# A change to a kernel

A Trainium2 kernel in Tile. Each change is traced through the code before it is run; then its result is given, and at the end why.

## The inputs

From the reference program:

~~~python
D_MODEL = 1024
BATCH = 1
SEQ = 256
DEPTH = 2
MIX_WIDTH = D_MODEL
M_HEADS = 4
M_HEAD_DIM = (MIX_WIDTH // 2) // M_HEADS
M_WIDTH = M_HEADS * M_HEAD_DIM
A_HEADS = 8
A_HEAD_DIM = (MIX_WIDTH - M_WIDTH) // A_HEADS
A_WIDTH = A_HEADS * A_HEAD_DIM
D_FF = 4 * D_MODEL
CONV_WIDTH = 5
M_CHUNK = 64
DILATED_PATTERNS = ((128, 1), (512, 4), (2048, 16))
BAND_BLOCK = 64
ROPE_THETA = 10000.0
NORM_EPS = 1e-6
NEG_INF = -1e30
IN_SPLITS = (M_WIDTH, M_WIDTH, M_WIDTH, M_WIDTH, 2 * M_HEADS, 2 * M_HEADS, A_WIDTH, A_WIDTH, A_WIDTH)
IN_WIDTH = 4 * M_WIDTH + 4 * M_HEADS + 3 * A_WIDTH
N_MIXERS = 2
POOL_WINDOWS = (2, 4, 8, 16)
POOL_GROUPS = len(POOL_WINDOWS)
POOL_GROUP_DIM = D_MODEL // POOL_GROUPS
N_HEADS = 16
N_KV_GROUPS = 4
HEADS_PER_GROUP = N_HEADS // N_KV_GROUPS
HEAD_DIM = D_MODEL // N_HEADS
Q_DIM = N_HEADS * HEAD_DIM
KV_DIM = N_KV_GROUPS * HEAD_DIM
N_BRANCHES = 3
IN_PROJ_DIM = Q_DIM + 2 * N_BRANCHES * KV_DIM + N_BRANCHES * N_HEADS
CMP_STRIDE = 16
def setup_inputs(seed=0):
    out = dict(first_inputs(seed))
    for name, value in second_inputs(seed + 1).items():
        if name != "x":
            out[name + "_2"] = value
    return out
def setup_inputs(seed=0):
    import zlib
    import numpy as np
    out = dict(_drawn_inputs(seed))
    spreads = {}
    factors = {'gate_i_b': 8.0,
     'head_norm_g': 3.848,
     'nsa_pe_k_2': 8.0,
     'nsa_w1_k_2': 3.085,
     'nsa_w2_k_2': 3.171,
     'nsa_pe_v_2': 3.909}
    for name, (base, spread) in spreads.items():
        noise = np.random.default_rng([zlib.crc32(name.encode()), seed]).standard_normal(out[name].shape)
        drawn = base * np.exp(spread * noise) if base else spread * noise
        out[name] = __import__('jax').numpy.asarray(drawn.astype(out[name].dtype))
    for name, factor in factors.items():
        out[name] = (out[name] * factor).astype(out[name].dtype)
    return out
~~~

## The kernel

This version passes the check below. Parts that the changes do not touch are left out, as marked.

~~~python
import math
from contextlib import ExitStack
import numpy as np
import concourse.bass as bass
import concourse.tile as tile
from concourse import mybir
from concourse.bass import ds
F32 = mybir.dt.float32
F32R = mybir.dt.float32r
BF16 = mybir.dt.bfloat16
I32 = mybir.dt.int32
AF = mybir.ActivationFunctionType
OP = mybir.AluOpType
AX = mybir.AxisListType
T, D = 256, 1024
KT = D // 128
# ... lines 17 to 20 left out
FE = 3584
FF2 = 2816
NE = 8
def _pack(parts):
    off, cols, n = {}, [], 0
    for name, a in parts:
        a = np.asarray(a, np.float32)
        full = np.zeros((128, a.shape[1]), np.float32)
        full[:a.shape[0]] = a
        off[name] = (n, a.shape[0], a.shape[1])
        cols.append(full)
        n += a.shape[1]
    return np.ascontiguousarray(np.concatenate(cols, 1)), off
def _rope_tables(pos):
    half = 32
    inv = np.power(np.float32(10000.0), -np.arange(half, dtype=np.float32) / np.float32(half)).astype(np.float32)
    ang = np.asarray(pos, np.float32)[:, None] * inv[None, :]
# ... lines 38 to 41 left out
def _consts():
# ... lines 43 to 51 left out
    two = lambda m: m.reshape(2, 128, -1).transpose(1, 0, 2).reshape(128, -1)
# ... lines 53 to 60 left out
    c1 = _pack([("perm", perm), ("cos", cos), ("sin", sin), ("lc", two(lc)),
                ("capf", capf), ("capb", capb)])
    c0 = _pack([("sel_li", sel_li), ("sel_lf", sel_lf)])
    A = np.zeros((4, T, T))
    for g, w in enumerate(POOL_W):
# ... lines 66 to 74 left out
    cv = np.full((T, 32), -NEG)
# ... lines 76 to 82 left out
    c3 = _pack([("perm", perm), ("cos", cos), ("sin", sin), ("ccos", ccos), ("csin", csin),
                ("diag", diag), ("cv", two(cv)), ("av", av.reshape(2, 128).T),
                ("dup", dup.reshape(128, -1))])
    su = (i[:, None] < i[None, :]).astype(np.float32)
    tri = (np.arange(8)[None, :] < np.arange(8)[:, None]).astype(np.float32)
# ... lines 88 to 94 stand in the diff
IDENT, (C0, O0), (C1, O1), (C2, O2), (C3, O3), (C4, O4) = _consts()
class Ctx:
    pass
def wide(pool, n, size, dt=F32, **kw):
    return pool.tile([128, size // 4], dt, **kw)[:, :n]
def bc(ap, n):
    return ap[..., None].to_broadcast(list(ap.shape) + [n])
def wload(K, src, kt, n, cut=1):
    raw = K.spare.pop(K.loads)() if K.loads in K.spare else K.raw.tile([128, 2048], F32, name="raw", tag="raw")
    K.loads += 1
    v = raw[:, :kt * n].rearrange("p (k n) -> p k n", k=kt)
    for q in range(0, kt, kt // cut):
        o = slice(q, q + kt // cut)
        with behind(K, K.line):
            last = K.nc.sync.dma_start(v[:, o, :], src[:, o, :])
    K.line = [last] if K.line else []
    return v
def wsplit(K, v, kt, n, perm=None, cut=1):
    nc = K.nc
    hi = K.hl.tile([128, 2048], F32R, name="whi", tag="whi")[:, :kt * n].rearrange("p (k n) -> p k n", k=kt)
    lo = K.hl.tile([128, 2048], F32R, name="wlo", tag="wlo")[:, :kt * n].rearrange("p (k n) -> p k n", k=kt)
    part = [slice(q, q + kt // cut) for q in range(0, kt, kt // cut)]
    for d, (h, l) in [(v[:, q], (hi[:, q], lo[:, q])) for q in part] if perm is None else [
            (v[:, k], (perm(hi[:, k]), perm(lo[:, k]))) for k in range(kt)]:
        if perm is not None:
            d = d.rearrange("p (a i d) -> p a i d", a=2, d=64)
        with behind(K, list(K.hold) + K.hold_at.pop(K.loads - 1, [])):
            nc.scalar.activation(h, d, AF.Copy)
            K.lo.tensor_tensor(l, d, h.bitcast(F32), op=OP.subtract)
    return hi, lo
def behind(K, hold=None):
    es = ExitStack()
# ... lines 127 to 132 stand in the diff
        self.per = per
        self.parts = []
        for k0 in range(0, kt, per):
            q = min(per, kt - k0)
            self.parts.append(wsplit(K, wload(K, src[:, k0:k0 + q, :], q, n, cut), q, n, perm, cut))
# ... lines 138 to 143 stand in the diff
    nc.tensor.matmul(ps, l[0], r[0], start=start, stop=False)
    nc.tensor.matmul(ps, l[0], r[1], start=False, stop=False)
    nc.tensor.matmul(ps, l[1], r[0], start=False, stop=stop)
def bank(K, tag):
    return K.ps.tile([128, 512], F32, name=tag, tag=tag, bufs=K.banks[tag])
def any_bank(K):
    K.flip = not K.flip
    return bank(K, "mm" if K.flip else "mx")
def evac_hl(K, dst_hi, dst_lo, ps):
    return (K.nc.scalar.activation(dst_hi, ps, AF.Copy),
            K.nc.vector.tensor_tensor(dst_lo, ps, dst_hi.bitcast(F32), op=OP.subtract))
def transpose_hl(K, xT, src, t, nk, k0=0):
    for q in range(0, nk, 4):
        n = min(4, nk - q)
        ps = any_bank(K).rearrange("p (a b) -> p a b", a=4)
        for j in range(n):
            K.nc.tensor.transpose(ps[:, j, :], src[:, (q + j) * 128:(q + j + 1) * 128], K.ident)
        last = evac_hl(K, xT[:, k0 + q:k0 + q + n, 0, t * 128:(t + 1) * 128],
                       xT[:, k0 + q:k0 + q + n, 1, t * 128:(t + 1) * 128], ps[:, :n, :])
    return last
def inv_sqrt(K, out, in_):
    n = in_.shape[1]
    return K.nc.gpsimd.tensor_tensor(out, in_, K.mhalf[:in_.shape[0], 0:1].to_broadcast([in_.shape[0], n]), op=OP.pow)
def row_bc(K, pool, src, n, name=None, tag=None, tile=None):
    t = pool.tile([128, n], F32, name=name, tag=tag or name) if tile is None else tile
    with K.tc.high_priority():
        K.nc.sync.dma_start(t, src[None, :].to_broadcast([128, n]))
    return t
def rms_factor(K, x, fill=None):
# ... lines 173 to 175 left out
    for h in range(2):
        if fill is not None:
            fill(h)
        K.last = [nc.scalar.activation(junk, x[:, h * 512:(h + 1) * 512], AF.Square, accum_out=ss[:, h:h + 1])]
    nc.vector.tensor_tensor(ss[:, 2:3], ss[:, 0:1], ss[:, 1:2], op=OP.add)
    nc.vector.tensor_scalar(ss[:, 2:3], ss[:, 2:3], 1.0 / D, 1e-6, op0=OP.mult, op1=OP.add)
    K.last.append(inv_sqrt(K, ss[:, 3:4], ss[:, 2:3]))
    return ss[:, 3:4]
def rms_scale(K, x, r, g, out):
    for h in range(2):
        o = slice(h * 512, (h + 1) * 512)
        last = K.nc.vector.scalar_tensor_tensor(out[:, o], x[:, o], r, g[:, o], op0=OP.mult, op1=OP.mult)
    return last
def layer_norm(K, pool, x, g, b, out, fill=None, done=None, hold=()):
# ... lines 190 to 192 left out
    with K.tc.high_priority():
        for h in range(2):
            if fill is not None:
# ... lines 196 to 202 left out
        for h in range(2):
            o = slice(h * 512, (h + 1) * 512)
            last = nc.vector.scalar_tensor_tensor(out[:, o], out[:, o], mv[:, 3:4], b[:, o], op0=OP.mult, op1=OP.add)
            if done is not None:
                done(h)
    return last
def out_rows(K, wo, yT, k0, nk, x, scale=None, ws=None, tiles=(0, 1)):
    ws = ws or [W(K, wo[:, q:q + 2, :], 2, 1024) for q in range(k0, k0 + nk, 2)]
    for t in tiles:
        for h in range(2):
            ps = bank(K, "mm")
            for n, w in enumerate(ws):
                gemm_tm(K, ps, w, h * 512, 512, yT, t, nk=2, k0=k0 + 2 * n, first=n == 0, last=n == len(ws) - 1)
            o = x[:, t, h * 512:(h + 1) * 512]
            if scale is None:
# ... lines 218 to 220 left out
class Halves:
    def __init__(self, pool, name):
        self.h = [pool.tile([128, KT // 2, 2, T], F32R, name=f"{name}{q}", tag=f"{name}{q}") for q in range(2)]
    def __getitem__(self, at):
        p, k, *rest = at
        a, b = (k.start, k.stop) if isinstance(k, slice) else (k, k)
        q = a // (KT // 2)
        a, b = a - q * (KT // 2), b - q * (KT // 2)
        return self.h[q][(p, slice(a, b) if isinstance(k, slice) else a, *rest)]
# ... lines 230 to 235 left out
def gemm_cm(K, ps, w, c0, m, xT, nk=KT):
    for k in range(nk):
        mm3(K.nc, ps, w(k, c0, c0 + m), chan(xT, k), k == 0, k == nk - 1)
def gemm_tm(K, ps, w, c0, n, xT, t, nk=KT, k0=0, first=True, last=True):
    for k in range(nk):
        mm3(K.nc, ps, tok(xT, k0 + k, t), w(k, c0, c0 + n), first and k == 0, last and k == nk - 1)
def residual(K, x, acc, t, scale):
    def fill(h):
        o = x[:, t, h * 512:(h + 1) * 512]
        K.nc.vector.scalar_tensor_tensor(o, o, scale, acc[t][h], op0=OP.mult, op1=OP.add)
    return fill
def acc_banks(K):
    return [[bank(K, "acc") for _ in range(2)] for _ in range(2)]
def down_chunk(K, acc, w, hT, nk, first, last, tiles=(0, 1)):
    for t in tiles:
        for h in range(2):
            gemm_tm(K, acc[t][h], w, h * 512, 512, hT, t, nk=nk, first=first, last=last)
def rope_cm(K, pool, ps, cos, sin, perm, out, name="rp", scale=1.0, tag="mm"):
    nc = K.nc
    n = ps.shape[1]
    if tag is None:
        sw = pool.tile([128, n], F32, name=name + "r", tag=name + "r", bufs=2)
        for q in range(4):
            nc.scalar.activation(sw[32 * q:32 * q + 32], ps[32 * (q ^ 1):32 * (q ^ 1) + 32], AF.Copy, scale=scale)
        nc.vector.scalar_tensor_tensor(out, ps, scale, cos, op0=OP.mult, op1=OP.mult)
# ... lines 261 to 264 left out
    nc.scalar.activation(raw, ps, AF.Copy, scale=scale)
# ... lines 266 to 276 left out
def dilated_half(K, pool, cst, qT, kT, v, yT, hq):
# ... lines 278 to 282 left out
    for hh in range(4):
        h = hq * 4 + hh
        pb = 64 * (h % 2)
        ps = bank(K, "acc")
        pt = ps.rearrange("p (j i) -> p j i", j=2)
# ... lines 288 to 294 left out
        for t in range(2):
            for j in range(2):
                nc.tensor.transpose(pt[:, j, t * 128:(t + 1) * 128], sm[:, t, j * 128:(j + 1) * 128], K.ident)
        if hh % 2:
            nc.vector.tensor_copy(pT, pt)
        else:
            nc.scalar.activation(pT, pt, AF.Copy)
# ... lines 302 to 310 left out
def rows_T(K, yT, src, nk, k0, tiles=(0, 1)):
    ps = bank(K, "mx")[:, :nk * 256].rearrange("p (k i) -> p k i", k=nk)
# ... lines 313 to 321 left out
    nc.scalar.activation(y, out, AF.Copy, scale=taps(2))
# ... lines 323 to 330 left out
def gate_rows(K, pool, cst, gT, S):
    nc = K.nc
    ps = bank(K, "acc").rearrange("p (a b) -> p a b", a=2)
# ... lines 334 to 336 left out
    gb = pool.tile([128, 4, 256], F32, name="gb", tag="qb")
# ... lines 338 to 340 left out
    LI, LF, FC, G, EN, TMP, TMP2, M = range(8)
    R = lambda q: gm if q == M else (ga if q < 4 else gb)[:36, q % 4, :]
# ... lines 343 to 347 left out
    nc.scalar.activation(R(TMP), R(TMP), AF.Exp, scale=-1.0)
    nc.scalar.activation(R(TMP), R(TMP), AF.Ln, bias=1.0)
    nc.vector.tensor_scalar(R(LF), R(TMP2), 0.0, None, op0=OP.min)
    nc.vector.tensor_tensor(R(LF), R(LF), R(TMP), op=OP.subtract)
# ... lines 352 to 354 left out
        nc.vector.tensor_tensor_scan(v(R(FC)), v(one), v(R(LF)), 0.0, op0=OP.mult, op1=OP.add)
    nc.vector.tensor_tensor(R(G), R(LI), R(FC), op=OP.subtract)
# ... lines 357 to 360 left out
    nc.vector.tensor_tensor(R(TMP), R(FC), R(M), op=OP.add)
    nc.scalar.activation(R(EN), R(TMP), AF.Exp, scale=-1.0)
    nc.vector.tensor_scalar(R(EN), R(EN), math.sqrt(128.0), None, op0=OP.mult)
    nc.vector.tensor_scalar(gm, gm, -1.0, None, op0=OP.mult)
    pt = bank(K, "acc")[:, :144].rearrange("p (q t c) -> p q t c", q=2, t=2)
    for q, src in enumerate((G, EN)):
# ... lines 367 to 371 left out
def mlstm_head(K, pool, cst, qT, kT, v1, gs, S, yT, h):
# ... lines 373 to 398 left out
    for t in range(2):
# ... lines 400 to 406 left out
        dn = pool.tile([128, 2], F32, name="dn", bufs=4)
# ... lines 408 to 424 left out
def hybrid_layer(K, x, L, A, cst, prm, n2g, gbias, rs, wv, late, pool2, ahead):
# ... lines 426 to 451 left out
        ps = bank(K, "mm")[:16, :256]
        gemm_cm(K, ps, wg, 0, 16, xT)
        gT = pool.tile([16, 256], F32, name="gT")
        nc.scalar.activation(gT, ps, AF.Identity, bias=gbias[:, L:L + 1])
        S = Ctx()
        gate_rows(K, pool, cst, gT, S)
        K.hold = []
# ... lines 459 to 502 left out
    junk = pool.tile([128, D], F32, name="sq")
# ... lines 504 to 508 left out
        ps = bank(K, "acc").rearrange("p (k i) -> p k i", k=2)
# ... lines 510 to 524 left out
    acc = acc_banks(K)
    NF = 8
    def up(f):
        w = w0 if f == 0 else W(K, wu[:, :, f * 512:(f + 1) * 512], KT, 512)
        K.hold = K.hold if f == 0 else []
        hT = pool.tile([128, 4, 2, T], F32R, name="hT", bufs=2)
# ... lines 531 to 543 left out
    hT = up(0)
    for f in range(NF - 1):
        nx = up(f + 1)
        down(f, hT)(0, 1)
        hT = nx
    last, rs = down(NF - 1, hT), []
    ahead = ahead(pool)
# ... lines 551 to 559 left out
    P = Ctx()
# ... lines 561 to 565 left out
    P.w = wsplit(K, raw, KT, 256)
    P.fg = row_bc(K, pool, A["final_g"], D, "fg")
    pc = pool.tile([128, C2.shape[1]], F32, name="poolc")
    nc.sync.dma_start(pc, A["c2"])
    P.amat = pc.rearrange("p (s g t) -> p s g t", s=2, g=4)
    P.g = row_bc(K, pool, A["ln_g_2"][0, 0], D, "lng")
    P.b = row_bc(K, pool, A["ln_b_2"][0, 0], D, "lnb")
# ... lines 573 to 581 left out
    ps = [any_bank(K).rearrange("p (q t) -> p q t", q=2) for _ in range(4)]
# ... lines 583 to 587 left out
    K.hold = []
# ... lines 589 to 601 left out
def ffn_layer(K, x, A, hold):
    nc = K.nc
    with ExitStack() as es:
# ... lines 605 to 610 left out
        K.lo = nc.gpsimd
        for c, K.hold in zip((0, FF2), hold):
            w.append(W(K, wg[:, :, c:c + 256], KT, 256))
        K.lo = nc.vector
# ... lines 615 to 619 left out
        acc = acc_banks(K)
        NF = FF2 // 256
        def first():
            hT = pool.tile([128, 2, 2, T], F32R, name="hT", bufs=3)
            sg = pool.tile([128, 512], F32, name="sg", bufs=2)
# ... lines 625 to 632 left out
        def up(f):
            w1 = W(K, wg[:, :, f * 256:(f + 1) * 256], KT, 256)
            w2 = W(K, wg[:, :, FF2 + f * 256:FF2 + (f + 1) * 256], KT, 256)
            hT = pool.tile([128, 2, 2, T], F32R, name="hT", bufs=3)
# ... lines 637 to 640 left out
            sg = pool.tile([128, 512], F32, name="sg", bufs=2)
# ... lines 642 to 650 left out
        hT = first()
        for f in range(NF - 3):
            nx = up(f + 1)
            down(f, hT)(0, 1)
            hT = nx
        hT = [hT, up(NF - 2), up(NF - 1)]
        last = [down(NF - 3 + n, hT[n]) for n in range(3)]
        last[0](0, 1)
        K.hold = []
# ... lines 660 to 665 left out
def causal_group(K, pool, diag, q, k, v, po, tiles):
    nc = K.nc
    ls = pool.tile([128, 2, 4], F32, name="nls", bufs=4)
    c0, c1 = 128 * tiles[0], 384 if tiles[-1] else 128
    for i in range(4):
        ps = pt = bank(K, "acc")
# ... lines 672 to 690 left out
def gated(K, pool, yg, po, r, first, tiles=(0, 1)):
# ... lines 692 to 694 left out
        K.nc.vector.tensor_tensor(yg, po, bc(r, 64), op=OP.mult)
        return
    tmp = pool.tile([128, 2, 4, 64], F32, name="ntmp", bufs=2)[:, s]
    K.nc.vector.tensor_tensor(tmp, po, bc(r, 64), op=OP.mult)
    K.nc.vector.tensor_tensor(yg, yg, tmp, op=OP.add)
def compressed_pair(K, pool, cst, qT, gp, kcb, vcb, gcol, yg, first):
    nc = K.nc
    ps = bank(K, "acc").rearrange("p (t a i n) -> p t a i n", t=2, a=2, i=4)
# ... lines 703 to 717 left out
    pt = bank(K, "acc")
# ... lines 719 to 731 left out
def nsa_layer(K, x, A, route):
    nc = K.nc
    with ExitStack() as es:
# ... lines 735 to 747 left out
        hold, K.hold = K.hold, []
# ... lines 749 to 818 left out
        def compressed():
# ... lines 820 to 829 left out
            for q in range(2):
                s = slice(64 * q, 64 * q + 64)
# ... lines 832 to 837 left out
        def causal(g, yg, first, tiles=(0, 1), branches=(0, 1)):
            gp, a = divmod(g, 2)
            s = slice(64 * a, 64 * a + 64)
            tt = slice(tiles[0], tiles[-1] + 1)
            for n in branches:
                po = bank(K, "mx").rearrange("p (t i d) -> p t i d", t=2, i=4)
                ls = causal_group(K, pool, diag, lambda i: qT[s, gp, i, :], kT[n][s, gp, :], vv[n][:, :, g, :], po, tiles)
                nc.vector.reciprocal(ls[:, tt], ls[:, tt])
                nc.vector.tensor_tensor(ls[:, tt], ls[:, tt], gcol[:, tt, 4 * g:4 * g + 4, 1 + n], op=OP.mult)
                gated(K, pool, yg, po, ls, first and n == branches[0], tiles)
        def project(g, yg, w=None, tiles=(0, 1)):
            yf = yg.rearrange("p t i d -> p t (i d)")
            yT = yTs[g % 2]
            rows_T(K, yT, [yf[:, t, :] for t in range(2)], 2, 0, tiles)
            out_rows(K, wo[:, 2 * g:2 * g + 2, :], yT, 0, 2, x, ALPHA if g == 0 else None, w and [w], tiles)
# ... lines 853 to 855 left out
        wkv.append(W(K, w_in[:, :, 2048:2560], KT, 512))
        K.hold = []
# ... lines 858 to 872 left out
        row_bc(K, pool, A["ln_g_2"][1, 0], D, tile=lg)
        row_bc(K, pool, A["ln_b_2"][1, 0], D, tile=lb)
# ... lines 875 to 885 left out
class Scratch:
    def __init__(self, tile):
        self.tile, self.at = tile, 0
    def __call__(self, *shape):
        n = int(np.prod(shape))
        v = self.tile[:, self.at:self.at + n]
        self.at += n
        if len(shape) == 1:
            return v
        names = "abcd"[:len(shape)]
        return v.rearrange(f"p ({' '.join(names)}) -> p {' '.join(names)}", **dict(zip(names[1:], shape[1:])))
class Route:
    def __init__(self, K, A):
        nc = K.nc
        self.K, self.off, n = K, {}, C4.shape[1]
        self.sc = sc = Scratch(K.xTp.tile([128, KT * T], F32, name="route", tag="xT0"))
        self.xT = K.xTp.tile([128, KT, T], F32, name="rxT", tag="xT1")
        ct, self.w = sc(n), sc(KT, 8)
        nc.sync.dma_start(ct, A["c4"])
        K.line = [nc.sync.dma_start(self.w, A["router"])]
        self.cst = lambda q: ct[:O4[q][1], O4[q][0]:O4[q][0] + O4[q][2]]
        onsu = K.xp.tile([128, 256], F32R, name="onsu", tag="junk")
        self.on, self.su = onsu[:, :128], onsu[:, 128:]
        nc.scalar.activation(self.on, self.cst("su"), AF.Identity, scale=0.0, bias=1.0)
        nc.scalar.activation(self.su, self.cst("su"), AF.Copy)
        self.Q, self.lg, self.rk = sc(6, 8), sc(2, 8), sc(2, 8)
        nc.gpsimd.tensor_copy(self.Q[:, 0, :], self.cst("i8"))
        self.msk = K.xp.tile([128, 2, 8], F32R, name="msk", tag="msk")
    def choose(self, x, t):
        K, nc, sc, w, xT, lg, rk, Q = self.K, self.K.nc, self.sc, self.w, self.xT, self.lg, self.rk, self.Q
        for q in range(2):
# ... lines 917 to 921 left out
            nc.scalar.activation(o, ps, AF.Copy)
        ps = bank(K, "acc")[:, :8]
# ... lines 924 to 941 left out
    def place(self, t):
        K, nc, Q, m = self.K, self.K.nc, self.Q, self.msk
        pr = bank(K, "acc")[:, :8]
# ... lines 945 to 948 left out
        if t:
            pl = bank(K, "acc")[:, :8]
# ... lines 951 to 954 left out
def route_order(K, pool, S):
# ... lines 956 to 980 left out
    nc.vector.tensor_tensor(ge, ge, cst("tri").rearrange("p (a b) -> p a b", a=8), op=OP.mult)
    nc.vector.tensor_tensor(gt, gt, ge, op=OP.add)
    pos = sc(8)
# ... lines 984 to 990 stand in the diff
    ri = pool.tile([1, 17], I32, name="ri")
    nc.vector.tensor_copy(ri[:, 0:16], R[0:1, 0:2, :].rearrange("p a b -> p (a b)"))
    ov = sc(9)[0:1]
    nc.vector.tensor_tensor(ov[:, 0:8], R[0:1, 1, :], cst("lim")[0:1, :], op=OP.is_gt)
    nc.vector.tensor_reduce(ov[:, 8:9], ov[:, 0:8], axis=AX.X, op=OP.max)
    nc.vector.tensor_copy(ri[:, 16:17], ov[:, 8:9])
    cw = pool.tile([128, 8, 2, 2], F32R, name="cw")
    for t in range(2):
        nc.vector.tensor_copy(cw[:, :, t, 0], R[:, 4 + t, :])
        nc.vector.tensor_tensor(cw[:, :, t, 1], R[:, 4 + t, :], cw[:, :, t, 0].bitcast(F32), op=OP.subtract)
    return R, ri, cw
# ... lines 1002 to 1007 stand in the diff
def buffer(K, pool, name, i, shape, dt, bufs):
    b = K.boxes.get(name)
    return b[i % len(b)] if b else pool.tile(shape, dt, name=name, bufs=bufs)
def select(K, pool, R, p, tl, tiles=(0, 1)):
    nc = K.nc
# ... lines 1013 to 1019 stand in the diff
                                R[:, 2 + t, p:p + 1], op0=OP.add, op1=OP.is_equal)
    if 1 in tiles:
        K.last = nc.vector.tensor_copy(tl.Pr, tl.P)
def gather(K, pool, x, R, cw, p, tl, n):
    gather_x(K, pool, x, R, p, tl, n)
    gather_w(K, pool, cw, p, tl, n)
def gather_x(K, pool, x, R, p, tl, n, between=None):
# ... lines 1027 to 1034 stand in the diff
        steps = [(k, t) for k in range(KT) for t in range(2)]
    else:
        select(K, pool, R, p, tl, [0])
        K.hold_at[K.loads + 2] = [K.last]
        steps = [(k, t) for t in range(2) for k in range(KT)]
    ps = {}
    hold = []
    for k, t in steps:
        if between is not None and (k, t) == (4, 0):
            hold = [between()]
            select(K, pool, R, p, tl, [1])
        if t == 0 and k % 4 == 0:
            ps[k] = bank(K, "mm")[:, :4 * m].rearrange("p (a b) -> p a b", a=4)
        k0 = k - k % 4
        with behind(K, hold):
            nc.tensor.matmul(ps[k0][:, k % 4, :], x[:, t, k * 128:(k + 1) * 128], tl.P[:, t, :m],
                             start=t == 0 and (between is None or k % 4 == 0),
# ... lines 1052 to 1058 stand in the diff
    tl.xg = xg
def gather_w(K, pool, cw, p, tl, n):
    nc = K.nc
    dbl = 2 if n == 0 else 1
    Pr = tl.Pr
    pp = bank(K, "mm")
    for t in range(2):
        nc.tensor.matmul(pp[:, t * 128:(t + 1) * 128], Pr[:, t, :], K.identr, start=True, stop=True)
# ... lines 1067 to 1073 stand in the diff
    nc = K.nc
    if tl.kind == "h":
        nc.tensor.matmul(ps, x[:, 0, :], w[0], start=start, stop=False)
# ... lines 1077 to 1090 stand in the diff
    def begin(E):
        if E.static is None:
            with behind(K, K.line):
# ... lines 1094 to 1145 stand in the diff
                    for k in range(4):
                        prod(K, tl, ps, tl.hT[f][:, k], w(k, h * 512, (h + 1) * 512), k == 0, k == 3)
                    if f == 0:
                        nc.vector.tensor_copy(tl.acc[h], ps)
                    else:
                        nc.vector.tensor_tensor(tl.acc[h], ps, tl.acc[h], op=OP.add)
                continue
            if f == 0:
                tl.acc = [bank(K, "acc") for _ in range(2)]
            for k in range(4):
                for h in range(2):
                    prod(K, tl, tl.acc[h], tl.hT[f][:, k], w(k, h * 512, (h + 1) * 512),
                         f == 0 and k == 0, f == NF - 1 and k == 3)
    def finish(E, f):
        tl, = E.tiles
        for h in range(2):
            w = W(K, E.dn[:, f * 4:f * 4 + 4, h * 512:(h + 1) * 512], 4, 512, cut=2 + 2 * h)
            for k in range(4):
                prod(K, tl, tl.acc[h], tl.hT[f][:, k], w(k, 0, 512), False, k == 3)
# ... lines 1165 to 1170 stand in the diff
            nc.scalar.activation(a[:, o], tl.acc[h], AF.Copy, scale=tl.cs)
            nc.vector.scalar_tensor_tensor(b[:, o], tl.acc[h], tl.cs, a[:, o].bitcast(F32),
# ... lines 1173 to 1178 stand in the diff
                o = slice(h * 512, (h + 1) * 512)
                ps = bank(K, "mm")
                nc.tensor.matmul(ps, tl.PT[:, t * 128:(t + 1) * 128], a[:, o], start=True, stop=False)
                nc.tensor.matmul(ps, tl.PT[:, t * 128:(t + 1) * 128], b[:, o], start=False, stop=True)
                nc.vector.tensor_tensor(y[:, t, o], ps, y[:, t, o], op=OP.add)
    def settle():
        if late:
            combine(late.pop(0))
        if late:
            weigh(late[0])
    steps = [(E, f) for E in experts for f in range(NF)]
    late, begun = [], set()
    N = len(steps)
    for i in range(N + 2):
        for E, f in steps[i:i + 3]:
# ... lines 1194 to 1196 left out
        if i < N:
            E, f = steps[i]
            if f == 0:
                for n in range(1, len(E.tiles)):
# ... lines 1201 to 1203 left out
        if hook is not None:
            hook(i)
# ... lines 1206 to 1211 left out
        if i >= 2:
# ... lines 1213 to 1217 left out
            if f == NF - 1:
                while late:
                    settle()
                late = list(E.tiles)
                weigh(late[0])
            yield E, f
    while late:
        settle()
def moe_layer(K, x, A, out, ps1, S):
# ... lines 1227 to 1233 stand in the diff
        H = lambda s0: (s0, "h")
        NF = FE // 512
        with K.tc.tile_pool(name="exp", reuse_waits="tile", bufs=1) as ep:
            ps1.close()
# ... lines 1238 to 1250 stand in the diff
            nc.vector.tensor_copy(K.identr, K.ident)
# ... lines 1252 to 1288 stand in the diff
            g = row_bc(K, fp, A["ln_g_2"][1, 1], D, "lng")
            b = row_bc(K, fp, A["ln_b_2"][1, 1], D, "lnb")
            o = fp.tile([128, 2, D], F32, name="o")
            hold = []
            for t in range(2):
                def store(h):
                    c = slice(h * 512, (h + 1) * 512)
                    nc.sync.dma_start(out[0, t * 128:(t + 1) * 128, c], o[:, t, c])
                hold = [layer_norm(K, fp, y[:, t, :], g, b, o[:, t, :], None, store, hold)]
def build(tc, A, out, stage=None):
    nc = tc.nc
    K = Ctx()
    K.lo = nc.vector
    K.tc, K.nc, K.hold, K.hold_at, K.spare, K.loads, K.line, K.boxes = tc, nc, [], {}, {}, 0, [], {}
    with ExitStack() as es:
        K.cons = es.enter_context(tc.tile_pool(name="cons", reuse_waits="tile", bufs=1))
        K.xp = es.enter_context(tc.tile_pool(name="xp", reuse_waits="tile", bufs=1))
        K.raw = es.enter_context(tc.tile_pool(name="raw", reuse_waits="tile", bufs=5))
        K.hl = es.enter_context(tc.tile_pool(name="hl", reuse_waits="tile", bufs=4))
        dense = es.enter_context(ExitStack())
        K.xTp = dense.enter_context(tc.tile_pool(name="xT", reuse_waits="tile", bufs=1))
# ... lines 1310 to 1316 stand in the diff
        ps1 = es.enter_context(ExitStack())
        K.ps = ps1.enter_context(tc.tile_pool(name="ps", reuse_waits="tile", bufs=4, space=bass.MemoryType.PSUM))
        x = K.xp.tile([128, 2, D], F32, name="x", tag="x")
# ... lines 1320 to 1324 left out
        with ExitStack() as ms:
            mlp = lambda: ms.enter_context(tc.tile_pool(name="mlp", reuse_waits="tile", bufs=1))
            if stage in (None, "hyb"):
                cp = ms.enter_context(tc.tile_pool(name="c1", reuse_waits="tile", bufs=1))
                ct = cp.tile([128, C1.shape[1]], F32, name="c1")
                cst = lambda n: (sel if n in O0 else ct)[:(O0 | O1)[n][1], (O0 | O1)[n][0]:(O0 | O1)[n][0] + (O0 | O1)[n][2]]
# ... lines 1331 to 1337 stand in the diff
                    nc.sync.dma_start(sel, A["c0"])
                    nc.sync.dma_start(ct, A["c1"])
                    nc.sync.dma_start(n2g, A["n2g"])
                    nc.vector.tensor_scalar(prm, prm, 0.5, None, op0=OP.mult)
                with ExitStack() as m0:
                    rs, wv = hybrid_layer(K, x, 0, A, cst, prm, n2g, gb, rs, None, consts,
                                          lambda: m0.enter_context(tc.tile_pool(name="mlp0", reuse_waits="tile", bufs=1)),
                                          lambda pool: first_weights(K, A, 1) if stage is None else None)
                if stage is None:
                    pools = []
                    mlp1 = lambda: pools.append(mlp()) or pools[0]
                    rs, ahead = hybrid_layer(K, x, 1, A, cst, prm, n2g, gb, rs, wv, lambda: None, mlp1,
                                             lambda pool: pool_ahead(K, A, pool))
                    scaled = pool_mix(K, x, rs, ahead, pools[0])
            elif stage == "pool":
# ... lines 1353 to 1357 left out
        if stage in (None, "nsa"):
            x, S = nsa_layer(K, x, A, stage is None)
        if stage in (None, "moe"):
            if S is None:
                S = Route(K, A)
                for t in range(2):
                    S.choose(x, t)
            moe_layer(K, x, A, out, ps1, S)
        else:
# ... lines 1367 to 1373 stand in the diff
    a["conv"] = f(np.asarray(inputs["conv_w"]).reshape(2 * 5 * 8, 128).T)
    a["n2g"] = f(np.asarray(inputs["norm2_g"]).reshape(16, 128).T)
# ... lines 1376 to 1381 stand in the diff
def kernel(**inputs):
    import concourse.bacc as bacc
    from concourse.bass_utils import run_bass_kernel_spmd
    nc = bacc.Bacc("TRN2", target_bir_lowering=False, num_devices=1)
    arrays, A = {}, {}
    for name, a in arrays_of(inputs).items():
        arrays[f"in_{name}_dram"] = a
        A[name] = nc.dram_tensor(f"in_{name}_dram", a.shape, mybir.dt.from_np(a.dtype), kind="ExternalInput").ap()
    out = nc.dram_tensor("out_0_dram", (1, T, D), F32, kind="ExternalOutput").ap()
# ... lines 1391 to 1394 left out
~~~

## The check

Each version is built for the chip and then run in the instruction-level simulator with its race detector on. The run must end, and the outputs must be finite and agree with the reference within bounds. A version can fail by a data race, a semaphore race, a deadlock, NaN or inf, wrong values, a read of memory that it has not written, or a refusal by the build. The simulator fills memory that was never written with NaN and refuses most reads of bytes that still belong to an earlier tile. Tile gives a tile its slot at its first write; tiles of one tag take their slots in the order in which the code first writes them, while other ready work may be reordered; a deadlock over slots is found when the kernel is built.

## Change 1, to the kernel above

~~~diff
--- before.py
+++ after.py
@@ -88,7 +88,7 @@
     c4 = _pack([("su", su[:128, :128]), ("iota", np.tile(i[:128], (128, 1))),
                 ("tri", np.tile(tri.reshape(1, 64), (128, 1))),
                 ("first", np.tile([1000.0] + [0.0] * 7, (128, 1))),
-                ("lim", np.array([[128.0, 192, 128, 256, 256, 64, 256, 256]])),
+                ("lim", np.array([[128.0, 192, 128, 256, 256, 64, 32, 256]])),
                 ("i8", np.tile(np.arange(8), (128, 1))),
                 ("i8p", np.tile(np.repeat(np.arange(8), 8), (128, 1)))])
     return ident.astype(np.float32), c0, c1, c2, c3, c4
@@ -127,6 +127,12 @@
     for ins in K.hold if hold is None else hold:
         es.enter_context(K.tc.issue_after(ins.ins))
     return es
+class Raw:
+    def __init__(self, K, src, kt, n):
+        self.per = min(kt, 2048 // n)
+        self.parts = [wload(K, src[:, k:k + self.per, :], self.per, n) for k in range(0, kt, self.per)]
+    def __call__(self, k, c0, c1):
+        return self.parts[k // self.per][:, k % self.per, c0:c1]
 class W:
     def __init__(self, K, src, kt, n, perm=None, per=None, cut=1):
         per = per or min(kt, 2048 // n)
@@ -138,6 +144,17 @@
     def __call__(self, k, c0, c1):
         hi, lo = self.parts[k // self.per]
         return hi[:, k % self.per, c0:c1], lo[:, k % self.per, c0:c1]
+class Packed:
+    def __init__(self, ap, per, k0=0, k1=None, n=slice(None)):
+        self.ap, self.per, self.k0, self.n = ap, per, k0, n
+    def __getitem__(self, at):
+        _, k, n = at
+        n = self.n if n == slice(None) else n
+        b, o = divmod(self.k0 + k.start, self.per)
+        q = k.stop - k.start
+        if o + q > self.per:
+            return Packed(self.ap, self.per, self.k0 + k.start, None, n)
+        return self.ap[b][:, o:o + q, n]
 def rows_kt(src):
     return src.rearrange("(k p) n -> p k n", p=128)
 def mm3(nc, ps, l, r, start, stop):
@@ -984,7 +1001,7 @@
     nc.vector.tensor_reduce(pos, gt, axis=AX.X, op=OP.add)
     nc.vector.tensor_tensor(ge, pos[:, None, :].to_broadcast([128, 8, 8]),
                             cst("i8p").rearrange("p (a b) -> p a b", a=8), op=OP.is_equal)
-    R = wide(pool, 48, 192 + 448, name="R").rearrange("p (a b) -> p a b", a=6)
+    R = wide(pool, 48, 192 + 64, name="R").rearrange("p (a b) -> p a b", a=6)
     for q in range(6):
         nc.vector.tensor_tensor(gt, ge, Q[:, q:q + 1, :].to_broadcast([128, 8, 8]), op=OP.mult)
         nc.vector.tensor_reduce(R[:, q, :], gt, axis=AX.X, op=OP.add)
@@ -1002,6 +1019,8 @@
 class Tile:
     def __init__(self, s0, kind):
         self.s0, self.kind = s0, kind
+        self.m = {"f": 128, "h": 64, "s": 64, "q": 32}[kind]
+        self.full = kind in "sq"
         self.xg, self.P, self.sb, self.sg, self.hT = None, None, False, {}, {}
     def take(self, o):
         self.xg, self.PT, self.cs = o.xg, o.PT, o.cs
@@ -1013,7 +1032,7 @@
     if tl.P is None:
         tl.P = pool.tile([128, 2, 128], F32, name="P", bufs=2)
         tl.Pr = pool.tile([128, 2, 128], F32R, name="Pr", bufs=2)
-    m = 64 if tl.kind == "h" else 128
+    m = tl.m
     src = K.iota[:, None, :m].to_broadcast([128, 128 // m, m])
     for t in tiles:
         K.last = nc.vector.tensor_scalar(tl.P[:, t, :].rearrange("p (a b) -> p a b", b=m), src, float(tl.s0),
@@ -1027,8 +1046,8 @@
     half = tl.kind == "h"
     dbl = 2 if n == 0 else 1
     nc = K.nc
-    m = 64 if half else 128
-    xg = buffer(K, pool, f"xg{n}", 0, [128, KT, m // 64, 128], F32R, dbl)
+    m = tl.m
+    xg = buffer(K, pool, f"xg{n}", 0, *([[128, KT, m], F32] if tl.full else [[128, KT, m // 64, 128], F32R]), dbl)
     if between is None:
         if tl.P is None:
             select(K, pool, R, p, tl)
@@ -1052,7 +1071,9 @@
                              stop=t == 1 and (between is None or k % 4 == 3))
         if t == 0 or k % 4 < 3:
             continue
-        if half:
+        if tl.full:
+            nc.scalar.activation(xg[:, k0:k0 + 4, :], ps[k0], AF.Copy)
+        elif half:
             evac_hl(K, xg[:, k0:k0 + 4, 0, 0:64], xg[:, k0:k0 + 4, 0, 64:128], ps[k0])
         else:
             evac_hl(K, xg[:, k0:k0 + 4, 0, :], xg[:, k0:k0 + 4, 1, :], ps[k0])
@@ -1067,7 +1088,8 @@
     for t in range(2):
         nc.tensor.matmul(pp[:, 256:258], Pr[:, t, :], cw[:, p, t, :], start=t == 0, stop=t == 1)
     tl.PT = pool.tile([128, 256], F32R, name=f"PT{n}", bufs=dbl)
-    tl.cs = K.csp.tile([128, 1], F32, name=f"cs{n}", bufs=dbl)
+    K.flip8 = (K.flip8 + 1) % 8
+    tl.cs = K.cs[:, K.flip8:K.flip8 + 1]
     nc.scalar.activation(tl.PT, pp[:, 0:256], AF.Copy)
     nc.vector.tensor_reduce(tl.cs, pp[:, 256:258], axis=AX.X, op=OP.add)
 def prod(K, tl, ps, x, w, start, stop):
@@ -1077,14 +1099,21 @@
         nc.tensor.matmul(ps, x[:, 0, :], w[1], start=False, stop=stop)
     else:
         mm3(nc, ps, (x[:, 0, :], x[:, 1, :]), w, start, stop)
-def fold(K, a, ps):
+def prod_full(K, tl, ps, c, x, w, start, stop):
+    K.nc.tensor.matmul(ps[tl.m * c:tl.m * c + tl.m], x, w, start=start, stop=stop)
+def fold(K, pool, a, ps, m=64):
     K.nc.scalar.activation(a, ps[64:128, :], AF.Copy)
     K.nc.vector.tensor_tensor(a, ps[0:64, :], a, op=OP.add)
-    return a
+    if m == 32:
+        b = pool.tile([32, 512], F32, name="fq")
+        K.nc.scalar.activation(b, a[32:64], AF.Copy)
+        K.nc.vector.tensor_tensor(a[0:32], a[0:32], b, op=OP.add)
+    return a[:m]
 class Expert:
-    def __init__(self, p, tiles, n0=0):
-        self.p, self.tiles, self.n0 = p, [Tile(*t) for t in tiles], n0
+    def __init__(self, p, tiles):
+        self.p, self.tiles = p, [Tile(*t) for t in tiles]
         self.static = 0 if p == 0 else None
+        self.full = self.tiles[0].full
 def run_experts(K, pool, A, x, R, ri, cw, y, experts, hook=None, last=False):
     nc = K.nc
     NF = FE // 512
@@ -1094,52 +1123,75 @@
                 e = nc.sync.value_load(ri[0:1, E.p:E.p + 1], min_val=0, max_val=NE - 1)
         else:
             e = E.static
-        E.gu = A["moe_w_gu_2"][0][ds(e, 1), :, :].rearrange("o (k p) n -> p (o k) n", p=128)
-        E.dn = A["moe_w_down_2"][0][ds(e, 1), :, :].rearrange("o (k p) n -> p (o k) n", p=128)
+        gu = A["moe_gu"][ds(e, 1)].rearrange("o c q p (k n) -> (o c) q p k n", k=4)
+        E.gu = [Packed(gu[c], 4) for c in range(2 * NF)]
+        E.dn = Packed(A["moe_dn"][ds(e, 1)].rearrange("o b p (k n) -> (o b) p k n", k=2), 2)
         for n, tl in enumerate(E.tiles):
-            tl.n = E.n0 + n
+            tl.n, tl.g = (f"l{E.p}", "l") if tl.full else (n, n)
         enter(E, 0)
     def enter(E, n):
         if E.tiles[n].xg is None:
             gather(K, pool, x, R, cw, E.p, E.tiles[n], E.tiles[n].n)
     def up1(E, f):
-        w = W(K, E.gu[:, :, f * 512:(f + 1) * 512], KT, 512)
+        w = (Raw if E.full else W)(K, E.gu[f], KT, 512)
         for tl in E.tiles:
             ps = bank(K, "mm")
             for k in range(KT):
-                prod(K, tl, ps, tl.xg[:, k], w(k, 0, 512), k == 0, k == KT - 1)
-            m = 64 if tl.kind == "h" else 128
-            a = buffer(K, pool, f"sg{tl.n}", E.p * NF + f, [128, 512], F32, 2)
-            nc.scalar.activation(a[:m], fold(K, a[:64], ps) if m == 64 else ps, AF.Silu)
+                if tl.full:
+                    G = 128 // tl.m
+                    prod_full(K, tl, ps, k % G, tl.xg[:, k], w(k, 0, 512), k < G, k >= KT - G)
+                else:
+                    prod(K, tl, ps, tl.xg[:, k], w(k, 0, 512), k == 0, k == KT - 1)
+            a = buffer(K, pool, f"sg{tl.g}", E.p * NF + f, [128, 512], F32, 2)
+            nc.scalar.activation(a[:tl.m], fold(K, pool, a[:64], ps, tl.m) if tl.m < 128 else ps, AF.Silu)
             tl.sg[f] = a
     def up2(E, f):
-        w = W(K, E.gu[:, :, FE + f * 512:FE + (f + 1) * 512], KT, 512)
+        w = (Raw if E.full else W)(K, E.gu[NF + f], KT, 512)
         for tl in E.tiles:
             ps = bank(K, "mm")
             for k in range(KT):
-                prod(K, tl, ps, tl.xg[:, k], w(k, 0, 512), k == 0, k == KT - 1)
-            m = 64 if tl.kind == "h" else 128
-            u = ps if m == 128 else fold(K, pool.tile([64, 512], F32, name="fu"), ps)
+                if tl.full:
+                    G = 128 // tl.m
+                    prod_full(K, tl, ps, k % G, tl.xg[:, k], w(k, 0, 512), k < G, k >= KT - G)
+                else:
+                    prod(K, tl, ps, tl.xg[:, k], w(k, 0, 512), k == 0, k == KT - 1)
+            m = tl.m
+            u = ps if m == 128 else fold(K, pool, pool.tile([64, 512], F32, name="fu"), ps, m)
             nc.vector.tensor_tensor(tl.sg[f][:m], u, tl.sg[f][:m], op=OP.mult)
     def mid(E, f):
         for tl in E.tiles:
             sg = tl.sg[f]
-            m = 64 if tl.kind == "h" else 128
-            h = buffer(K, pool, f"hT{tl.n}", E.p * NF + f, [128, 4, m // 64, 128], F32R, 2)
+            m = tl.m
+            h = buffer(K, pool, f"hT{tl.g}", E.p * NF + f,
+                       *([[128, 4, m], F32] if tl.full else [[128, 4, m // 64, 128], F32R]), 2)
             pt = bank(K, "mm")[:, :4 * m].rearrange("p (a b) -> p a b", a=4)
             for j in range(4):
                 nc.tensor.transpose(pt[:, j, :], sg[:m, j * 128:(j + 1) * 128], K.ident[:m, :m])
-            if m == 64:
+            if tl.full:
+                nc.vector.tensor_copy(h, pt)
+            elif m == 64:
                 evac_hl(K, h[:, :, 0, 0:64], h[:, :, 0, 64:128], pt)
             else:
                 evac_hl(K, h[:, :, 0, :], h[:, :, 1, :], pt)
             tl.hT[f] = h
     def down(E, f):
-        w = W(K, E.dn[:, f * 4:f * 4 + 4, :], 4, 1024)
+        w = (Raw if E.full else W)(K, E.dn[:, f * 4:f * 4 + 4, :], 4, 1024)
         for tl in E.tiles:
+            if tl.full:
+                if f == 0:
+                    tl.acc = [bank(K, "acc") for _ in range(2)]
+                for k in range(4):
+                    for h in range(2):
+                        if tl.m == 32:
+                            prod_full(K, tl, tl.acc[h], 2 * (k % 2) + (h ^ (k // 2)), tl.hT[f][:, k],
+                                      w(k, h * 512, (h + 1) * 512), f == 0, f == NF - 1)
+                        else:
+                            prod_full(K, tl, tl.acc[h], h ^ (k % 2), tl.hT[f][:, k],
+                                      w(k, h * 512, (h + 1) * 512), f == 0 and k < 2, f == NF - 1 and k >= 2)
+                continue
             if tl.sb:
                 if f == 0:
-                    a = pool.tile([128, D], F32, name="sacc")
+                    a = buffer(K, pool, "sacc", 0, [128, D], F32, 1)
                     tl.acc = [a[:, 0:512], a[:, 512:1024]]
                 for h in range(2):
                     ps = bank(K, "mm")
@@ -1165,6 +1217,9 @@
             weigh(tl, [h])
             combine(tl, [h])
     def weigh(tl, halves=(0, 1)):
+        if K.weighed is not None and K.weighed[0] is not tl:
+            K.weighed[1]()
+        K.weighed = tl, lambda: combine(tl, halves)
         a, b = K.ye
         for h in halves:
             o = slice(h * 512, (h + 1) * 512)
@@ -1173,6 +1228,9 @@
                                            op0=OP.mult, op1=OP.subtract)
         tl.y = a, b
     def combine(tl, halves=(0, 1)):
+        if K.weighed is None or K.weighed[0] is not tl:
+            return
+        K.weighed = None
         a, b = tl.y
         for t in range(2):
             for h in halves:
@@ -1227,7 +1285,7 @@
     nc = K.nc
     with ExitStack() as es:
         pool = es.enter_context(K.tc.tile_pool(name="moe", reuse_waits="tile", bufs=1))
-        K.csp = pool
+        K.cs, K.flip8 = pool.tile([128, 8], F32, name="cs"), 0
         K.identr = pool.tile([128, 128], F32R, name="identr")
         K.iota = pool.tile([128, 128], F32, name="iota")
         F0, F1 = (0, "f"), (128, "f")
@@ -1238,13 +1296,13 @@
             K.ps = es.enter_context(K.tc.tile_pool(name="psx", reuse_waits="tile", bufs=1,
                                                    space=bass.MemoryType.PSUM))
             K.banks = {"mm": 4, "acc": 4}
-            spare = [("xg0", 2), ("xgr0", 1), ("box0", 1), ("box1", 1), ("box2", 1)]
-            for q in range(5):
-                for n in range(q > 0, 5):
+            spare = [("xg0", 2), ("more", 1), ("box0", 1), ("box1", 1), ("box2", 1)]
+            for q in range(44):
+                for n in range(q > 0, 5 if q < 2 else 2):
                     K.spare[K.loads + 7 + 9 * q + n] = lambda n=n: ep.tile(
                         [128, 2048], F32, name=f"spare{n}", tag=spare[n][0], bufs=spare[n][1])
             nc.vector.tensor_copy(K.iota, S.cst("iota"))
-            E = [Expert(p, t) for p, t in enumerate(([F0], [F0, H(128)], [F0], [F0], [F0], [H(0)], [H(0)], [H(0)]))]
+            E = [Expert(p, t) for p, t in enumerate(([F0], [F0, H(128)], [F0], [F0], [F0], [(0, "s")], [(0, "q")], [(0, "q")]))]
             gather_x(K, ep, x, S.Q, 0, E[0].tiles[0], 0, lambda: S.place(1))
             K.hold_at[K.loads + 3] = [K.last]
             R, ri, cw = route_order(K, pool, S)
@@ -1252,37 +1310,42 @@
             gather_w(K, ep, cw, 0, E[0].tiles[0], 0)
             y = K.xTp.tile([128, 2, D], F32, name="y", tag="xT0")
             ye = K.xTp.tile([128, 2, D], F32R, name="ye", tag="xT1")
-            K.ye = ye[:, 0], ye[:, 1]
+            K.ye, K.weighed = (ye[:, 0], ye[:, 1]), None
             for t in range(2):
                 nc.vector.tensor_scalar(y[:, t, :], x[:, t, :], ALPHA, None, op0=OP.mult)
             go = lambda *a: run_experts(K, ep, A, x, R, ri, cw, y, *a)
             E[1].tiles[1].sb = True
-            E[5].n0 = E[6].n0 = 2
-            ahead = [(1, E[1].tiles[0]), (1, E[1].tiles[1]), (5, E[5].tiles[0]), (6, E[6].tiles[0])]
+            ahead = [(1, 0), (1, 1), (5, 0), (6, 0), (7, 0)]
             def boxes():
-                b = [ep.tile([128, 2048], t, name=f"box{n}", tag=f"box{n}") for n, t in enumerate((F32R, F32, F32R))]
-                cut = lambda q, n: [b[q][:, c:c + n] for c in range(0, 2048, n)]
-                x, g, h = cut(0, 1024), cut(1, 512), cut(2, 512)
-                for n in range(2):
-                    K.boxes[f"xgr{n + 1}"] = [x[n].rearrange("p (k o m) -> p k o m", o=1, m=128)]
-                    K.boxes[f"sg{n + 1}"] = g[2 * n:2 * n + 2]
-                    K.boxes[f"hT{n + 1}"] = [v.rearrange("p (k o m) -> p k o m", o=1, m=128) for v in h[2 * n:2 * n + 2]]
+                b = [ep.tile([128, 2048], t, name=f"box{n}", tag=f"box{n}") for n, t in enumerate((F32R, F32, F32))]
+                g = [b[1][:, c:c + 512] for c in range(0, 2048, 512)]
+                K.boxes["xg1"] = [b[0][:, 0:1024].rearrange("p (k o m) -> p k o m", o=1, m=128)]
+                K.boxes["hT1"] = [b[0][:, c:c + 512].rearrange("p (k o m) -> p k o m", o=1, m=128) for c in (1024, 1536)]
+                K.boxes["sg1"], K.boxes["sgl"], K.boxes["sacc"] = g[0:2], g[2:4], [b[2][:, 0:1024]]
+                for p, c, m in ((5, 1024, 64), (6, 1536, 32), (7, 1792, 32)):
+                    K.boxes[f"xgl{p}"] = [b[2][:, c:c + KT * m].rearrange("p (k m) -> p k m", m=m)]
             def hook(i):
-                n = i - NF - 3
-                if n == -1:
+                if i == 2:
                     boxes()
-                if -1 <= n < 3:
-                    select(K, ep, R, *ahead[n + 1])
-                if 0 <= n < 4:
-                    gather(K, ep, x, R, cw, *ahead[n], f"r{n}" if n < 3 else 0)
-            light = go([E[5], E[6]])
-            for e, f in go([E[q] for q in (0, 7, 1, 2, 3, 4)], hook, True):
-                for _ in range({1: 2, 2: 1}.get(e.p, 0)):
-                    next(light, None)
+                if 1 <= i <= len(ahead):
+                    p, n = ahead[i - 1]
+                    select(K, ep, R, p, E[p].tiles[n])
+                if 2 <= i <= len(ahead) + 1:
+                    p, n = ahead[i - 2]
+                    gather(K, ep, x, R, cw, p, E[p].tiles[n], f"l{p}" if p > 1 else n)
+            light, done, due = go([E[5], E[6], E[7]]), 0, 0.0
+            rate = (0.4, 1.35, 0.45, 0.45, 0.45)
+            for q, (e, f) in enumerate(go([E[q] for q in (0, 1, 2, 3, 4)], hook, True)):
+                if q >= 3 * (len(ahead) + 1):
+                    due += rate[e.p]
+                while done < int(due) and next(light, None):
+                    done += 1
+            for _ in light:
+                pass
             over = nc.values_load(ri[0:1, 16:17], min_val=0, max_val=1)
             with K.tc.If(over > 0):
                 K.line = []
-                rest = ((0, F1), (1, H(192)), (2, F1), (3, H(128)), (5, H(64)), (6, H(64)), (7, H(64)))
+                rest = ((0, F1), (1, H(192)), (2, F1), (3, H(128)), (5, H(64)), (6, H(32)), (7, H(32)))
                 for _ in go([Expert(p, [t]) for p, t in rest]):
                     pass
         with K.tc.tile_pool(name="fin", reuse_waits="tile", bufs=1) as fp:
@@ -1310,7 +1373,7 @@
         K.banks, K.flip = {"mm": 2, "mx": 2, "acc": 4}, False
         K.ident = K.cons.tile([128, 128], F32, name="ident")
         nc.scalar.dma_start(K.ident, A["ident"])
-        half = K.cons.tile([128, 2], F32, name="mhalf")
+        half = K.cons.tile([128, 4], F32, name="mhalf")
         K.mhalf = half[:, 0:1]
         nc.vector.memset(K.mhalf, -0.5)
         nc.scalar.activation(half[:, 1:2], K.mhalf, AF.Square)
@@ -1331,7 +1394,7 @@
                 prm = K.cons.tile([128, 80], F32, name="prm")
                 sel = K.cons.tile([128, 72], F32, name="sel")
                 n2g = K.cons.tile([128, 16], F32, name="n2g")
-                gb = K.cons.tile([16, 2], F32, name="gb")
+                gb = half[:16, 2:4]
                 def consts():
                     nc.sync.dma_start(gb, A["gate_b"])
                     nc.sync.dma_start(prm, A["conv"])
@@ -1367,7 +1430,7 @@
             nc.sync.dma_start(out[0].rearrange("(t p) d -> p t d", p=128), x)
 _INS = ["x", "norm1_g", "w_in", "head_norm_g", "w_out", "w_up", "w_down", "final_g",
         "ln_g_2", "ln_b_2", "pool_w_2", "pool_scale_2", "nsa_w_in_2", "nsa_w1_k_2", "nsa_w2_k_2",
-        "nsa_w1_v_2", "nsa_w2_v_2", "nsa_w_out_2", "ffn_w_gu_2", "ffn_w_down_2", "moe_w_gu_2", "moe_w_down_2"]
+        "nsa_w1_v_2", "nsa_w2_v_2", "nsa_w_out_2", "ffn_w_gu_2", "ffn_w_down_2"]
 def arrays_of(inputs):
     f = lambda a: np.ascontiguousarray(np.asarray(a))
     a = {n: f(inputs[n]) for n in _INS}
@@ -1376,6 +1439,10 @@
     a["gate_b"] = f(np.concatenate([np.asarray(inputs["gate_i_b"]), np.asarray(inputs["gate_f_b"])], 1).T)
     a["nsa_small"] = f(np.concatenate([np.asarray(inputs[f"nsa_w2_{s}_2"])[0] for s in "kv"]
                                       + [np.asarray(inputs[f"nsa_pe_{s}_2"])[0].reshape(16, 128).T for s in "kv"], 1))
+    a["moe_gu"] = f(np.asarray(inputs["moe_w_gu_2"])[0].reshape(NE, 2, 4, 128, 14, 512)
+                    .transpose(0, 4, 1, 3, 2, 5).reshape(NE, 14, 2, 128, 2048))
+    a["moe_dn"] = f(np.asarray(inputs["moe_w_down_2"])[0].reshape(NE, 14, 2, 128, 1024)
+                    .transpose(0, 1, 3, 2, 4).reshape(NE, 14, 128, 2048))
     a["router"] = f(np.asarray(inputs["moe_router_2"])[0].reshape(8, 128, 8).transpose(1, 0, 2))
     a["ident"], a["c0"], a["c1"], a["c2"], a["c3"], a["c4"] = IDENT, C0, C1, C2, C3, C4
     return a
~~~

### Trace

1. The hunks, in order.
- `lim[6]` goes from 256 to 32.
- `Raw` loads weights without the hi/lo split. `Packed` indexes repacked DRAM weights.
- `R` shrinks to 256 bytes, 64 columns, 48 used.
- `Tile` gains `m` and `full`. `select` and `gather_x` use `tl.m`, and a full tile gets an F32 `xg`.
- `tl.cs` becomes a column of one `[128, 8]` tile.
- `prod_full`, a 32-row `fold` with tile `fq`; `n0` is removed.
- `up1`, `up2`, `mid`, `down` get full branches; `sacc` goes through `buffer`.
- `weigh` and `combine` gain the `K.weighed` state.
- `moe_layer`: spare table, expert kinds, `boxes`, `hook`, pacing of `light`, `rest`.
- `gb` becomes columns 2:4 of `mhalf`.
- `moe_gu` and `moe_dn` are repacked on the host.

2. Repacking. `moe_w_gu` rows split as q·512 + k·128 + p, and the transpose gives (e, c, q, p, k, n). `W(K, E.gu[f], 8, 512)` has per = 4. `[:, 0:4, :]` gives b = 0 and `[:, 4:8, :]` gives b = 1. For `E.dn` with per = 2, `[:, 4f:4f+4, :]` has o + q = 4 > 2 and returns a `Packed` with k0 = 4f. The inner slices give b = 2f and 2f+1, reaching 13 of 14 at f = 6. In `finish` with n = 512, `W` takes per = `min(4, 4)` = 4. Then `src[:, 0:4, :]` again has 0 + 4 > 2 and returns a `Packed`. `wload` slices it in pieces of `kt // cut` = 2 or 1, which resolve to real APs: cut 4 gives (b, o) = (12,0), (12,1), (13,0), (13,1). The column slice is carried in `self.n`. The indices are right.

3. Full tiles. With m = 32, G = 4 and k = 0..7 go to partition groups 0,1,2,3,0,1,2,3, with start on k < 4. The Trainium skill, PSUM — Partial Sum Buffer, states that a first matmul clears bits only on the quadrants it writes, so the four groups are independent. `fold` adds partitions 64:128 onto 0:64, then 32:64 onto 0:32 through `fq`. Both SBUF inputs of that last add start at partition 0. In `down` with m = 32, h = 0 maps k = 0..3 to c = 0, 2, 1, 3, and h = 1 to 1, 3, 0, 2. Each group takes one k per f, started at f = 0. With m = 64, h = 0 gives c = 0, 1, 0, 1, started at k < 2. `P` repeats the selection 128/m times, so the scatter matmul sums the groups. All 128 partitions of `acc` are written.

4. `cs` columns. `gather_w` is called for E0, five times from `hook`, then for E2, E3 and E4: nine calls, on columns 1..7, 0, 1. Column 1 is rewritten at E4's begin, near step 26, and E0 was weighed at step 8. Column 2 is rewritten only inside the `If`. No live column is lost. `gb` is loaded in `consts`, in columns apart from 0 and 1.

5. Do `hook`'s tiles come in time? `select` runs at i = 1..5 and `gather` at i = 2..6, one step behind, with `P` at bufs 2. `boxes()` runs at i = 2, before `xg1` is first needed at i = 3. The box cuts are 1024+512 = 1536, 1536+256 = 1792 and 1792+256 = 2048, which fit. Spares `box0..2` exist only for q < 2. The lines that call `begin` are left out.

6. The weigh/combine state in `settle`. `weigh(A)` sets the state to A. If the other generator calls `weigh(B)` first, `K.weighed[1]()` combines A and clears the state, and B is then weighed. A's later `combine` returns early because the state names B. For E1's two tiles, `combine(tile0)` precedes `weigh(tile1)`. Each tile is combined once on this path.

7. The state in `finish`: `weigh(tl, [h])` then `combine(tl, [h])`. For h = 0 the state is set, then cleared by `combine`. For h = 1 it is set anew, so both halves are added. A pending light tile is combined first, with both of its halves. This closes.

8. Pacing and the `acc` banks (4). `due` starts at q = 18. The main generator yields one item per down step, (E0, 0..6) as q = 0..6, E1 as q = 7..13, E2 as q = 14..20, unless the left-out lines yield more. The threshold `3 * (len(ahead) + 1)` and the sum of the rates suggest checking this. Seven steps per expert give 7 × (0.4+1.35+0.45×3) = 21.7 for 21 light steps only with no skip. With three yields per step, 21 × 1.35 alone exceeds 21. The yields at lines 1203 and 1211 are left out. With one yield per step, q = 18..34 gives 17 × 0.45 = 7.65, so 7 light items run interleaved and 14 run in `for _ in light`. With three yields, `light` yields 63 items, and due = 3×0.4 + 21×1.35 + 62×0.45 = 57.45. That count fits 63 closely, and the threshold 18 then falls after hook step 6, so three yields per step is the consistent reading.

9. Bank count under that reading. A main expert holds 2 `acc` banks from its first `down` to its `weigh`, which is traced right after its last `down`. A light expert does the same. At most one of each is open, so 2 + 2 = 4. E1's second tile uses `sacc` in SBUF. `weigh` at f = 6 precedes the next expert's first `down` in the same generator, so the slot's readers are traced before the new writer. A delayed `combine` reads `ye` and `PT`, not `acc`.

10. `PT` and `xg` lifetimes. `PTl5`, `PTl6`, `PTl7` and `PT1` have separate names. `PT0` and `xg0` have two slots. `xg0` is shared with spare 0, now up to q = 43, at load offsets up to 7 + 387. The expert phase has 8×7×6 = 336 main loads plus 294 in `rest`, so some spares are taken inside the `If`. A spare is a short-lived tile, and a full expert's `Raw` holds it until its matmuls finish. During E0, `xg0` of E0 and of E1 (gathered at i = 2) both live until E0's last `up2` at about step 6 or 7, and they fill both slots. Spare 0 is requested only for q = 0, since `range(q > 0, ...)` starts at 1 afterwards, at load offset 7, the second step. That comes before or near E1's gather, and it frees once its split is done. Later q use tag `more` with one slot.

11. Overflow. `lim` now reads 128, 192, 128, 256, 256, 64, 32, 256. Slot 7 covers only 32 rows with kind "q", yet `lim[7]` stays 256; slots 3 and 4 likewise carry 256 with 128 rows. The experts appear to be sorted by count, apart from the forced first one, so slot 7 holds no more than slot 6 and `lim[6]` = 32 guards it. `rest` covers slots 6 and 7 for rows 32..95 only, where the old code reached 127. If slot 6 holds more than 96 tokens, rows would be dropped. Of 512 assignments, the sixth and seventh ranked of seven exceeding 96 would need more than 512 in total, since 6 × 97 = 582. Rows 32..95 suffice.

12. Inside the `If`, `rest` tiles have n = 0 and use `xg0`, `sg0`, `hT0` and `PT0`, none of them boxes. The final `settle` loops leave `K.weighed` empty before it.

13. Weighing. No printed line shows a certain fault. The riskiest access is the shared `ye` pair between the two generators, closed by `K.weighed[1]()` in `weigh`. Remaining risks are SBUF space, whose total cannot be formed, slot waits on `more` and `raw`, and the fp32 matmuls into partition groups. The forecast is a pass.

Verdict before the run: it passes the check (chance of passing: 66 in 100).

### Result

The version deadlocked.

~~~text
DeadlockException: Deadlock detected!
Tile spare2_10275 (needed by I-10276, InstDMACopy from kernel.py::109) is waiting for a slot of tag 'box0' of pool 'exp' (bufs=1); all of that tag's slots are held by box0_10032.
Tile P_10513 (needed by I-10515, InstTensorScalarPtr from kernel.py::1038) is waiting for a slot of tag 'P' (without tag= or offset=, a tile's tag is its name) of pool 'exp' (bufs=2); all of that tag's slots are held by P_10194, P_10350.
If the tiles on a line above must be live at the same time, raise bufs= for their tag or give some of them another tag.
  line 1458, in kernel: with tile.TileContext(nc, schedule_with_timeline_sim=True) as tc:
~~~

## Trying a fix

The first line says `spare2_10275` waits for the one slot of `box0`, held by `box0_10032`; `P_10513` waits on `P_10194` and `P_10350`, likely behind it. Spare 2 sits at load offsets 7 + 2 = 9 and, for `q` = 1, 7 + 9 + 2 = 18. With a likely order of up1, hook, up2 and down, two loads each, offset 9 falls in iteration 2 and 18 in iteration 3. The change moved `boxes()` to `i == 2`, and `gather` writes `xg1` into `box0` at i = 3; E1 needs it much later. So the spare at 18 waits for E1 behind its own load. Box spares must therefore end with `q` = 0; later boxes would starve the early gathers.

~~~diff
--- before.py
+++ after.py
@@ -1299,5 +1299,5 @@
             spare = [("xg0", 2), ("more", 1), ("box0", 1), ("box1", 1), ("box2", 1)]
             for q in range(44):
-                for n in range(q > 0, 5 if q < 2 else 2):
+                for n in range(q > 0, 5 if q < 1 else 2):
                     K.spare[K.loads + 7 + 9 * q + n] = lambda n=n: ep.tile(
                         [128, 2048], F32, name=f"spare{n}", tag=spare[n][0], bufs=spare[n][1])
~~~

The box tags now serve spares only at offsets 9, 10 and 11, likely iteration 2, whose splits free them before `xg1` and `xgl5` are written. Loads 18, 19 and 20 go to `raw` with its five slots, so no space is added. The risk is a second fault that the deadlock hid: the light experts' slots, the shared `ye` pair, or the `more` spares that run on into the `If`. Nothing printed makes one certain. Chance of passing: 70 in 100.

The patched version passed the check.

The run confirms that ending the box spares at `q` = 0 cures the deadlock, and the check reported no second fault; the patched version was not run on a chip. The iteration numbers rest on left-out lines. Loads 18, 19 and 20 give up their extra buffers. "Must" is too strong: moving `boxes()` and the gathers later together may also serve, as they stood later before the change. "Starve" is wrong too, since `buffer` then falls back to `pool.tile`.

## Why change 1 failed

The check's rule decides the case: a tile takes its slot at its first write, and tiles of one tag are first written in code order. A one-slot tag can serve temporary tiles before the first write of the long-lived one, or after its last use, but not a temporary tile that the work before that last use needs.

Before the change the spare table ran to offset 7 + 36 + 4 = 47, and `boxes()` was called at `n == -1`, which is i = 9. The change cut the box spares to two rounds but moved the boxes seven iterations earlier.

On a chip. The build stops while the instructions are being ordered, so no program exists and nothing reaches a chip.

The trace in hindsight. Step 5 touched the place and left it: "Spares `box0..2` exist only for q < 2." The sentence is true, but the step never converted q into load offsets and offsets into steps, though it had noted that `xg1` is first needed at i = 3. Step 10 placed only spare 0 by its load offset. Its "Later q use tag `more` with one slot" leaves out the box spares at q = 1, and its "now up to q = 43, at load offsets up to 7 + 387" is false of spare 0, which exists only at q = 0; it is `more` that runs to q = 43, at offset 395. Step 13's "No printed line shows a certain fault" rested on that gap.

Step 8's reading of three yields per step was inferred from the rates; one `yield E, f` is printed.

To carry over. When a long-lived tile that shares a one-slot tag with temporary tiles is first written earlier, convert each temporary tile's load index into a loop step. Check that each one comes before the long-lived tile's first write, or that the long-lived tile's last use does not depend on it.
